# Loading of the first expert's units at the mixer-to-MoE boundary: slot order, separate loads for slots 14 and 15, and a new home for the router norm's parameters

A Trainium2 kernel in raw Bass, reviewed for correctness before it was run.

## The reference

~~~python
import math
import jax, jax.numpy as jnp
from jax import lax
import numpy as np
D_MODEL = 1024
BATCH = 1
SEQ = 256
DEPTH = 2
CHUNK = 64
Q_BLOCK = 128
HEAD_DIM = 64
N_HEADS_DIFF = 4
N_HEADS_SB = 4
N_HEADS_FOX = 4
DIFF_VDIM = 2 * HEAD_DIM
WIDTH_DIFF = N_HEADS_DIFF * DIFF_VDIM
WIDTH_SB = N_HEADS_SB * HEAD_DIM
WIDTH_FOX = N_HEADS_FOX * HEAD_DIM
N_BRANCH = 3
ROPE_THETA = 10000.0
N_EXPERTS = 8
TOP_K = 2
D_FF = 3584
ALPHA = (2 * DEPTH) ** 0.25
BETA = (8 * DEPTH) ** -0.25
N_DENSE = (DEPTH + 1) // 2
N_MOE = DEPTH // 2
SPLIT_SIZES = (
    N_HEADS_DIFF * 2 * HEAD_DIM,
    N_HEADS_DIFF * 2 * HEAD_DIM,
    WIDTH_DIFF,
    WIDTH_SB, WIDTH_SB, WIDTH_SB,
    WIDTH_FOX, WIDTH_FOX, WIDTH_FOX,
    N_HEADS_FOX,
    N_BRANCH * D_MODEL,
)
N_IN = sum(SPLIT_SIZES)
kernel_name = "hybrid_diff_stickbreak_fox_moe_deepnorm"
def layer_norm(x, g, b, eps=1e-5):
    xf = x.astype(jnp.float32)
    mu = jnp.mean(xf, axis=-1, keepdims=True)
    var = jnp.mean(jnp.square(xf - mu), axis=-1, keepdims=True)
    y = (xf - mu) * lax.rsqrt(var + eps) * g.astype(jnp.float32) + b.astype(jnp.float32)
    return y.astype(x.dtype)
def rms_norm(x, g, eps=1e-6):
    xf = x.astype(jnp.float32)
    y = xf * lax.rsqrt(jnp.mean(jnp.square(xf), axis=-1, keepdims=True) + eps) * g.astype(jnp.float32)
    return y.astype(x.dtype)
def rope(x, pos):
    half = x.shape[-1] // 2
    inv = ROPE_THETA ** (-jnp.arange(half, dtype=jnp.float32) / half)
    ang = pos[:, None] * inv[None, :]
    cos, sin = jnp.cos(ang), jnp.sin(ang)
    xf = x.astype(jnp.float32)
    x1, x2 = xf[..., :half], xf[..., half:]
    return jnp.concatenate([x1 * cos - x2 * sin, x2 * cos + x1 * sin], axis=-1).astype(x.dtype)
def _heads(t, n_heads, d):
    B, S, _ = t.shape
    return t.reshape(B, S, n_heads, d).transpose(0, 2, 1, 3)
def _merge_heads(o):
    B, H, S, d = o.shape
    return o.transpose(0, 2, 1, 3).reshape(B, S, H * d)
def _q_blocks(q):
    B, H, S, d = q.shape
    return q.reshape(B, H, S // Q_BLOCK, Q_BLOCK, d).transpose(2, 0, 1, 3, 4)
def _from_blocks(o):
    n, B, H, QB, d = o.shape
    return o.transpose(1, 2, 0, 3, 4).reshape(B, H, n * QB, d)
def diff_attention(q, k, v, lam):
    B, H, _, S, d = q.shape
    n_blk = S // Q_BLOCK
    k_chunk = jnp.arange(S) // CHUNK
    q_blk = q.reshape(B, H, 2, n_blk, Q_BLOCK, d).transpose(3, 0, 1, 2, 4, 5)
    scale = d ** -0.5
    def body(args):
        qb, i = args
        q_chunk = (i * Q_BLOCK + jnp.arange(Q_BLOCK)) // CHUNK
        mask = k_chunk[None, :] <= q_chunk[:, None]
        s = jnp.einsum('bhmqd,bhmkd->bhmqk', qb, k).astype(jnp.float32) * scale
        p = jax.nn.softmax(jnp.where(mask, s, -jnp.inf), axis=-1)
        w = p[:, :, 0] - lam * p[:, :, 1]
        return jnp.einsum('bhqk,bhkv->bhqv', w.astype(v.dtype), v)
    o = lax.map(body, (q_blk, jnp.arange(n_blk)))
    return o.transpose(1, 2, 0, 3, 4).reshape(B, H, S, v.shape[-1])
def stick_breaking_attention(q, k, v):
    B, H, S, d = q.shape
    n_blk = S // Q_BLOCK
    k_pos = jnp.arange(S)
    scale = d ** -0.5
    def body(args):
        qb, i = args
        q_pos = i * Q_BLOCK + jnp.arange(Q_BLOCK)
        mask = k_pos[None, :] < q_pos[:, None]
        z = jnp.einsum('bhqd,bhkd->bhqk', qb, k).astype(jnp.float32) * scale
        u = jnp.where(mask, jax.nn.softplus(z), 0.0)
        suffix = lax.cumsum(u, axis=u.ndim - 1, reverse=True) - u
        log_a = -jax.nn.softplus(-z) - suffix
        a = jnp.where(mask, jnp.exp(jnp.where(mask, log_a, -jnp.inf)), 0.0)
        return jnp.einsum('bhqk,bhkd->bhqd', a.astype(v.dtype), v)
    return _from_blocks(lax.map(body, (_q_blocks(q), jnp.arange(n_blk))))
def forgetting_attention(q, k, v, log_f):
    B, H, S, d = q.shape
    n_blk = S // Q_BLOCK
    k_pos = jnp.arange(S)
    scale = d ** -0.5
    F = jnp.cumsum(log_f, axis=-1)
    F_blk = F.reshape(B, H, n_blk, Q_BLOCK).transpose(2, 0, 1, 3)
    def body(args):
        qb, fq, i = args
        q_pos = i * Q_BLOCK + jnp.arange(Q_BLOCK)
        mask = k_pos[None, :] <= q_pos[:, None]
        s = jnp.einsum('bhqd,bhkd->bhqk', qb, k).astype(jnp.float32) * scale
        s = s + fq[..., :, None] - F[:, :, None, :]
        p = jax.nn.softmax(jnp.where(mask, s, -jnp.inf), axis=-1)
        return jnp.einsum('bhqk,bhkd->bhqd', p.astype(v.dtype), v)
    return _from_blocks(lax.map(body, (_q_blocks(q), F_blk, jnp.arange(n_blk))))
def token_mixers(h, layer, w_in, b_forget, lam_q1, lam_k1, lam_q2, lam_k2, diff_norm_g,
                 w_up_diff, w_up_sb, w_up_fox, w_out):
    B, S, D = h.shape
    pos = jnp.arange(S, dtype=jnp.float32)
    proj = h @ w_in
    offsets = [int(c) for c in np.cumsum(SPLIT_SIZES)[:-1]]
    (dq, dk, dv, sq, sk, sv, fq, fk, fv, f_logit, g_logit) = jnp.split(proj, offsets, axis=-1)
    dq = rope(dq.reshape(B, S, N_HEADS_DIFF, 2, HEAD_DIM).transpose(0, 2, 3, 1, 4), pos)
    dk = rope(dk.reshape(B, S, N_HEADS_DIFF, 2, HEAD_DIM).transpose(0, 2, 3, 1, 4), pos)
    lam_init = 0.8 - 0.6 * math.exp(-0.3 * layer)
    f32 = jnp.float32
    lam = (jnp.exp(jnp.sum(lam_q1.astype(f32) * lam_k1.astype(f32)))
           - jnp.exp(jnp.sum(lam_q2.astype(f32) * lam_k2.astype(f32))) + lam_init)
    o_diff = diff_attention(dq, dk, _heads(dv, N_HEADS_DIFF, DIFF_VDIM), lam)
    o_diff = _merge_heads(rms_norm(o_diff, diff_norm_g) * (1.0 - lam_init))
    o_sb = _merge_heads(stick_breaking_attention(
        _heads(sq, N_HEADS_SB, HEAD_DIM), _heads(sk, N_HEADS_SB, HEAD_DIM),
        _heads(sv, N_HEADS_SB, HEAD_DIM)))
    log_f = jax.nn.log_sigmoid(f_logit.astype(f32) + b_forget.astype(f32)).transpose(0, 2, 1)
    o_fox = _merge_heads(forgetting_attention(
        _heads(fq, N_HEADS_FOX, HEAD_DIM), _heads(fk, N_HEADS_FOX, HEAD_DIM),
        _heads(fv, N_HEADS_FOX, HEAD_DIM), log_f))
    gates = jax.nn.sigmoid(g_logit.reshape(B, S, N_BRANCH, D))
    merged = (gates[:, :, 0] * (o_diff @ w_up_diff)
              + gates[:, :, 1] * (o_sb @ w_up_sb)
              + gates[:, :, 2] * (o_fox @ w_up_fox))
    return merged @ w_out
def swiglu(h, w_gate, w_up, w_down):
    return (jax.nn.silu(h @ w_gate) * (h @ w_up)) @ w_down
def moe_ffn(h, w_router, b_router, w_gate, w_up, w_down):
    B, S, D = h.shape
    hf = h.reshape(B * S, D)
    logits = (hf @ w_router).astype(jnp.float32) + b_router.astype(jnp.float32)
    top_v, top_i = lax.top_k(logits, TOP_K)
    top_w = jax.nn.softmax(top_v, axis=-1)
    combine = jnp.sum(jax.nn.one_hot(top_i, N_EXPERTS, dtype=jnp.float32) * top_w[..., None], axis=1)
    combine = combine.astype(h.dtype)
    out = jnp.zeros_like(hf)
    for e in range(N_EXPERTS):
        out = out + combine[:, e:e + 1] * swiglu(hf, w_gate[e], w_up[e], w_down[e])
    return out.reshape(B, S, D)
def setup_inputs(seed: int = 0) -> dict:
    key = jax.random.key(seed)
    ks = jax.random.split(key, 32)
    f32 = jnp.float32
    n = lambda k, shape: jax.random.normal(k, shape, dtype=f32)
    D = D_MODEL
    col_scale = np.concatenate([
        np.full(SPLIT_SIZES[0] + SPLIT_SIZES[1], 1.0, np.float32),
        np.full(SPLIT_SIZES[2], BETA, np.float32),
        np.full(2 * WIDTH_SB, 1.0, np.float32), np.full(WIDTH_SB, BETA, np.float32),
        np.full(2 * WIDTH_FOX, 1.0, np.float32), np.full(WIDTH_FOX, BETA, np.float32),
        np.full(N_HEADS_FOX + N_BRANCH * D, 1.0, np.float32)])
    return {
        "x": n(ks[0], (BATCH, SEQ, D)),
        "ln_in_g": 1.0 + 0.05 * n(ks[1], (D,)),
        "ln_in_b": 0.02 * n(ks[2], (D,)),
        "w_in": n(ks[3], (DEPTH, D, N_IN)) * (D ** -0.5) * jnp.asarray(col_scale),
        "b_forget": 3.0 + 0.5 * n(ks[4], (DEPTH, N_HEADS_FOX)),
        "lam_q1": 0.1 * n(ks[5], (DEPTH, HEAD_DIM)),
        "lam_k1": 0.1 * n(ks[6], (DEPTH, HEAD_DIM)),
        "lam_q2": 0.1 * n(ks[7], (DEPTH, HEAD_DIM)),
        "lam_k2": 0.1 * n(ks[8], (DEPTH, HEAD_DIM)),
        "diff_norm_g": 1.0 + 0.05 * n(ks[9], (DEPTH, DIFF_VDIM)),
        "w_up_diff": n(ks[10], (DEPTH, WIDTH_DIFF, D)) * (WIDTH_DIFF ** -0.5) * BETA,
        "w_up_sb": n(ks[11], (DEPTH, WIDTH_SB, D)) * (WIDTH_SB ** -0.5) * BETA,
        "w_up_fox": n(ks[12], (DEPTH, WIDTH_FOX, D)) * (WIDTH_FOX ** -0.5) * BETA,
        "w_out": n(ks[13], (DEPTH, D, D)) * (D ** -0.5) * BETA,
        "ln_mix_g": 1.0 + 0.05 * n(ks[14], (DEPTH, D)),
        "ln_mix_b": 0.02 * n(ks[15], (DEPTH, D)),
        "ln_ffn_g": 1.0 + 0.05 * n(ks[16], (DEPTH, D)),
        "ln_ffn_b": 0.02 * n(ks[17], (DEPTH, D)),
        "w_gate_dense": n(ks[18], (N_DENSE, D, D_FF)) * (D ** -0.5),
        "w_up_dense": n(ks[19], (N_DENSE, D, D_FF)) * (D ** -0.5) * BETA,
        "w_down_dense": n(ks[20], (N_DENSE, D_FF, D)) * (D_FF ** -0.5) * BETA,
        "w_router": n(ks[21], (N_MOE, D, N_EXPERTS)) * (D ** -0.5),
        "b_router": 0.01 * n(ks[22], (N_MOE, N_EXPERTS)),
        "w_gate_moe": n(ks[23], (N_MOE, N_EXPERTS, D, D_FF)) * (D ** -0.5),
        "w_up_moe": n(ks[24], (N_MOE, N_EXPERTS, D, D_FF)) * (D ** -0.5) * BETA,
        "w_down_moe": n(ks[25], (N_MOE, N_EXPERTS, D_FF, D)) * (D_FF ** -0.5) * BETA,
    }
def reference(x, ln_in_g, ln_in_b, w_in, b_forget, lam_q1, lam_k1, lam_q2, lam_k2,
              diff_norm_g, w_up_diff, w_up_sb, w_up_fox, w_out, ln_mix_g, ln_mix_b,
              ln_ffn_g, ln_ffn_b, w_gate_dense, w_up_dense, w_down_dense, w_router,
              b_router, w_gate_moe, w_up_moe, w_down_moe):
    h = layer_norm(x, ln_in_g, ln_in_b)
    for l in range(DEPTH):
        y = token_mixers(h, l, w_in[l], b_forget[l], lam_q1[l], lam_k1[l], lam_q2[l],
                         lam_k2[l], diff_norm_g[l], w_up_diff[l], w_up_sb[l], w_up_fox[l],
                         w_out[l])
        h = layer_norm(ALPHA * h + y, ln_mix_g[l], ln_mix_b[l])
        if l % 2 == 0:
            j = l // 2
            y = swiglu(h, w_gate_dense[j], w_up_dense[j], w_down_dense[j])
        else:
            j = l // 2
            y = moe_ffn(h, w_router[j], b_router[j], w_gate_moe[j], w_up_moe[j], w_down_moe[j])
        h = layer_norm(ALPHA * h + y, ln_ffn_g[l], ln_ffn_b[l])
    return h
_drawn_inputs = setup_inputs
def setup_inputs(seed=0):
    import zlib
    import numpy as np
    out = dict(_drawn_inputs(seed))
    spreads = {}
    factors = {'b_forget': 63.664,
     'lam_q1': 7.364,
     'lam_k1': 2.983,
     'lam_q2': 5.02,
     'lam_k2': 6.701,
     'diff_norm_g': 8.0,
     'b_router': 23.538,
     'w_up_fox': 2.863}
    for name, (base, spread) in spreads.items():
        noise = np.random.default_rng([zlib.crc32(name.encode()), seed]).standard_normal(out[name].shape)
        drawn = base * np.exp(spread * noise) if base else spread * noise
        out[name] = __import__('jax').numpy.asarray(drawn.astype(out[name].dtype))
    for name, factor in factors.items():
        out[name] = (out[name] * factor).astype(out[name].dtype)
    return out
~~~

## The kernel before

This version passed the check below.

Parts that the change does not touch are left out, as marked.

~~~python
import math
from collections import namedtuple
from contextlib import ExitStack
import numpy as np
import concourse.bass as bass
from concourse import mybir
F32 = mybir.dt.float32
F32R = mybir.dt.float32r
I32 = mybir.dt.int32
ALU = mybir.AluOpType
ACT = mybir.ActivationFunctionType
AX = mybir.AxisListType.X
P = 128
D = 1024
SEQ = 256
DEPTH = 2
TILES = SEQ // P
KT = D // P
CHUNK = 64
HD = 64
N_EXP = 8
D_FF = 3584
FC = D_FF // 512
ALPHA = (2 * DEPTH) ** 0.25
QKV = 3072
NF = 4
LO_ROW = 96
NEG = -1e30
LAM_INIT = [0.8 - 0.6 * math.exp(-0.3 * l) for l in range(DEPTH)]
MIX_UNITS, ITEM_UNITS = 36, 42
MIX_BASE = [0, MIX_UNITS + ITEM_UNITS]
DENSE_BASE = MIX_UNITS
MOE_BASE = 2 * MIX_UNITS + ITEM_UNITS
U_F, U_GATE, U_UP, U_OUT = 12, 14, 26, 32
SLOTS_A, SLOTS = 7, 16
FIRST_SLOTS = (10, 11, 2, 3, 8, 9, 4, 5, 12, 13, 16, 17, 20, 21, 6, 7, 0, 1, 14, 15, 18, 19)
IN_CAT, IN_UPPER, IN_ACT = 20, 21, 18
RING = tuple(slot for slot in FIRST_SLOTS if slot < SLOTS)
LOOP_SLOTS = 14
HRING, MOE_HRING = 4, 3
KIND = "SSBSSBSS"
POS_RANK = [0, 7, 1, 6, 5, 2, 4, 3]
FIRST_EXPERT = N_EXP - 1
CAP = {"B": 128, "S": 64}
SEQUENCE = [(kind, position) for position, kind in enumerate(KIND)]
STATIC_ITEMS = len(SEQUENCE) - 1
ITEM_AT = [MOE_BASE + ITEM_UNITS * i for i in range(len(SEQUENCE))]
LOOP_BASE = ITEM_AT[STATIC_ITEMS]
LEVELS = 3
OVER, PLACES = 5, LEVELS * N_EXP
POSITIONS = 8 + OVER
Groups = namedtuple("Groups", "width units gate up down")
WHOLE = Groups([1024, 1024, 1024, 512], [4, 4, 4, 2], [0, 8, 20, 32], [4, 12, 24, 34], [16, 28, 36, 40])
SMALL_MIX = 1920
RT = 824
GROUPS = [("diff", 1), ("sb", 1), ("fox", 1), ("diff", 0), ("sb", 0), ("fox", 0)]
BANK = [2, 2, 4, 2, 4, 2]
Q_BLK = {"diff": 0, "sb": 8, "fox": 12}
K_BLK = {"diff": 4, "sb": 10, "fox": 14}
CAT_OFF = {"diff": 0, "sb": 512, "fox": 768}
FREED_BY = [0, 1, 1, 2, 3, 4]
ROUNDS_BEFORE = [0, 2, 4, 6, 7, 8]
ROUNDS = 9
JOB = [(0, 0, 2), (0, 1, 3), (1, 0, 4), (1, 1, 5)]
HEADS_JOB = [(1, 0, 4), (1, 1, 5), (0, 0, 2), (0, 1, 4)]
MERGED_JOB = [(0, 0, 6), (1, 0, 7), (0, 1, 4), (1, 1, 5)]
LATE_JOB = [(0, 0, 4), (0, 1, 5), (1, 0, 6), (1, 1, 7)]
SCATTER_BANKS = (4, 5, 6, 7)
COLS = {}
N_CONST = 0
# ... lines 71 to 76 left out
PARAM_LOADS = 6
def mix_words(k):
    if U_F <= k < U_GATE:
        return 4 * NF
    return 1024 if U_UP <= k < U_OUT and (k - U_UP) % 3 else 2048
def constants():
    c = np.zeros((P, N_CONST), np.float32)
# ... lines 84 to 106 left out
    put("cos", np.concatenate([np.tile(cos[P * t:P * t + P], (1, 2)) for t in range(TILES)], 1))
# ... lines 108 to 111 left out
def mixer_stream(w_in, w_up_diff, w_up_sb, w_up_fox, w_out):
    stream = np.zeros((DEPTH, MIX_UNITS, P, 2048), w_in.dtype)
    def put(k, w, r0, r1, c0, c1):
        part = w[:, r0:r1, c0:c1].reshape(DEPTH, -1, P, c1 - c0).transpose(0, 2, 1, 3)
        stream[:, k, :, 0:mix_words(k)] = part.reshape(DEPTH, P, -1)
    for hk in range(2):
        r = 512 * hk
# ... lines 119 to 128 left out
def item_stream(w_gate, w_up, w_down):
# ... lines 130 to 150 left out
    return pairs.reshape(n, ITEM_UNITS // 2, P, 4096)
def slot_of(g):
    if g < MOE_BASE:
        return g % SLOTS_A
    if g >= LOOP_BASE:
        g = LOOP_BASE - SLOTS + (g - LOOP_BASE) % LOOP_SLOTS
    k = g - MOE_BASE
    return FIRST_SLOTS[k] if k < len(FIRST_SLOTS) else RING[(k - len(FIRST_SLOTS)) % SLOTS]
LAST_PARAMS = slot_of(LOOP_BASE - SLOTS + LOOP_SLOTS)
SLOT_USES = {}
PREVIOUS_IN_SLOT = {}
for _g in range(LOOP_BASE + ITEM_UNITS):
    _before = [x for x in range(_g) if slot_of(x) == slot_of(_g)][-1:]
    PREVIOUS_IN_SLOT[_g] = _before[0] if _before else None
    SLOT_USES[_g] = 1 + (SLOT_USES[_before[0]] if _before else 0)
USES_PER_ITEM = ITEM_UNITS // LOOP_SLOTS
PAIR_USES = {}
for _g in range(MOE_BASE, LOOP_BASE + ITEM_UNITS, 2):
    PAIR_USES[_g] = PAIR_USES[_g + 1] = 1 + sum(slot_of(x) == slot_of(_g) for x in range(MOE_BASE, _g, 2))
SPLIT_UNITS = [g for g in range(LOOP_BASE + ITEM_UNITS)
               if g < MOE_BASE or SEQUENCE[max(i for i, a in enumerate(ITEM_AT) if a <= g)][0] != "S"]
PIECES = 4
IN_PIECES = [0] + [ITEM_AT[i] for i, (_kind, _) in enumerate(SEQUENCE) if _kind == "B"]
SPLIT_INDEX = {_g: _q + (PIECES - 1) * sum(_p <= _g for _p in IN_PIECES) for _q, _g in enumerate(SPLIT_UNITS)}
F_PART = {_b + U_F + _hk: _hk for _b in MIX_BASE for _hk in range(2)}
FULL_UNITS = [g for g in SPLIT_UNITS if g not in F_PART]
FULL_MIX = MOE_BASE - len(F_PART)
HI_SLOT = {_g: _q % HRING if _g < MOE_BASE else (2, 3, 1)[(_q - FULL_MIX) % MOE_HRING]
           for _q, _g in enumerate(FULL_UNITS)}
HI_BEFORE = {_g: ([x for x in FULL_UNITS[:_q] if HI_SLOT[x] == HI_SLOT[_g]] or [None])[-1]
             for _q, _g in enumerate(FULL_UNITS)}
HI_LAST = [max(x for x in FULL_UNITS if x < MOE_BASE and HI_SLOT[x] == s) for s in range(HRING)]
for _g, _hk in F_PART.items():
    HI_BEFORE[_g] = ([x for x in F_PART if x < _g and F_PART[x] == _hk] or [None])[-1]
def build(nc, x, consts, ln_in, w_mix, b_forget, lam_qk, diff_g,
          ln_mix, ln_ffn, w_router, b_router, w_item, out):
    with ExitStack() as ctx:
        cursor = [18 * 1024]
# ... lines 189 to 235 left out
        q_stage = at("q_stage", [P, 2, TILES, 512], F32, p_at)
        ln_gb = at("ln_gb", [P, 2, D], F32, p_at)
        hd_hi = at("hd_hi", [P, KT, SEQ], F32R, qkT_at)
        hd_lo = at("hd_lo", [P, KT, SEQ], F32R, qkT_at + KT * SEQ * 4)
# ... lines 240 to 251 left out
        lo_b = at("lo_b", [P, SLOTS - SLOTS_A - 1, 2048], F32R, ring_b_at)
        x_rt = at("x_rt", [P, KT, SEQ], F32, act_at)
        centred = at("centred", [P, D], F32, act_at + KT * SEQ * 4)
        cursor[0] = act_at
        x_hi = place("x_hi", [P, KT, P], F32R)
        x_lo = place("x_lo", [P, KT, P], F32R)
        hid_hi = place("hid_hi", [P, KT, P], F32R)
        hid_lo = place("hid_lo", [P, KT, P], F32R)
        cursor[0] = shared_at
        rt = place("rt", [P, RT])
        sig_at = cursor[0]
        sig = place("sig", [P, 1024])
        hid_at = cursor[0]
        hid = place("hid", [P, 1024])
        d_at = cursor[0]
        d_hi = place("d_hi", [P, D], F32R)
        d_lo = at("d_lo", [P, D], F32R, hid_at)
        d_end = at("d_end", [P, D], F32, d_at)
        hidT = at("hidT", [P, 6, P], F32, d_at)
        prod = at("prod", [P, 512], F32, sig_at + 512 * 4)
        scat = place("scat", [P, TILES, P], F32R)
        gath = place("gath", [P, TILES, P])
        x_small = at("x_small", [P, KT, 64], F32, cst_at + COLS["tri"][0] * 4)
        assert cursor[0] <= ring_b_at, (cursor[0], ring_b_at)
        assert ln_at + 8192 <= ring_b_at + 8192, (ln_at, ring_b_at)
        def raw(slot):
            if slot == IN_CAT:
                return raw_cat[:, :]
            if slot == IN_UPPER:
                return raw_upper[:, :]
            if slot >= IN_ACT:
                return raw_act[:, slot - IN_ACT, :]
            if slot >= SLOTS:
                return raw_x[:, slot - SLOTS, :]
            return raw_a[:, slot, :] if slot <= SLOTS_A else raw_b[:, place_in_b(slot), :]
        def raw_pair(slot):
            if slot >= SLOTS:
# ... lines 289 to 307 left out
        def kept(n):
            a = used[0]
            used[0] += n
            return small[:, a:a + n]
        lamq = scratch(DEPTH * 4 * HD).rearrange("p (l m d) -> p l m d", l=DEPTH, m=4)
        diffg = scratch(P)
        bfc = scratch(DEPTH)[0:NF, :]
        diffg2 = scratch(DEPTH * P).rearrange("p (l f) -> p l f", l=DEPTH)
        lam_s = scratch(2)
        lam_e = scratch(2)
# ... lines 318 to 368 left out
        ftab = tab[:, 4, :]
        ov = tab[:, 5, 0:N_EXP]
        inc = route(PLACES)
        exc = route(PLACES)
        ov2 = route(PLACES)
        over_vals = route(5 * PLACES).rearrange("p (r b) -> p r b", r=5)
        osel = prod[:, 512 - OVER * PLACES:512].rearrange("p (a b) -> p a b", a=OVER)
        pair_gt, pair_eq = (prod[:, 128 * k:128 * k + 128].rearrange("p (t a b) -> p t a b", t=TILES, a=N_EXP) for k in range(2))
        assert rused[0] <= RT, rused[0]
        itab = ctx.enter_context(nc.sbuf_tensor("itab", [P, 16], I32))
        w_rt = ctx.enter_context(nc.sbuf_tensor("w_rt", [P, KT, N_EXP], F32))
        ps = ctx.enter_context(nc.psum_tensor("ps", [P, 8, 512], F32))
        def sem(name):
            return ctx.enter_context(nc.semaphore(name))
        s_raw = [sem(f"raw_loaded_{s}") for s in range(SLOTS_A)]
        s_pair = [sem(f"pair_loaded_{s}") for s in range(SLOTS // 2 + 2)]
        s_in_cat = sem("unit_in_cat_loaded")
        s_in_upper = sem("unit_in_upper_loaded")
        s_last = [sem(f"block_{j}_of_last_unit_loaded") for j in range(2)]
        s_hi = sem("hi_split")
        s_lo = sem("lo_split")
        s_used = sem("unit_used")
        s_cst = sem("const_loaded")
        s_par = sem("params_loaded")
        s_x = [sem(f"x_loaded_{t}") for t in range(TILES)]
        s_id = sem("ident_loaded")
        s_gbf = sem("first_ln_params_loaded")
        s_gb = sem("ln_params_loaded")
        s_gbl = sem("last_ln_params_loaded")
        s_lnd = sem("ln_params_used")
        s_h = sem("h_ready")
        s_tp = sem("transposed")
        s_tph = sem("transposed_hi")
        s_tpl = sem("transposed_lo")
        s_y = sem("first_tile_summed")
        s_rv = sem("variance_ready")
        s_rr = sem("root_ready")
# ... lines 406 to 471 left out
        s_passed = sem("waits_passed")
        s_out = sem("output_stored")
        def norm_done(norm, t, half):
            return (norm * TILES + t) * 2 + half + 1
        def hold(eng, semaphore, value):
            eng.wait_ge(semaphore, value)
            eng.sem_inc(s_passed, 1)
        FIRST_BANKS = (4, 5)
        WHOLE_UNIT = (slice(0, 2048),)
        UNIT_PIECES = tuple(slice(2048 // PIECES * piece, 2048 // PIECES * (piece + 1)) for piece in range(PIECES))
        BIG = [k != "S" for k, _ in SEQUENCE]
        def bigs_before(i):
            return sum(BIG[:i])
        def arrival(g):
            if g < MOE_BASE:
                return s_raw[slot_of(g)], 16 * SLOT_USES[g]
            if slot_of(g) in (IN_CAT, IN_UPPER):
                return s_in_cat if slot_of(g) == IN_CAT else s_in_upper, 16
            return s_pair[slot_of(g) // 2], 16 * PAIR_USES[g]
        class Item:
            def __init__(self, i, turn=None):
                self.turn = turn
                self.big = BIG[i]
                self.n = i if turn is None else turn + i
                kind, position = SEQUENCE[i]
                self.col = position if turn is None else turn + position
                self.of = WHOLE
                self.bigs = bigs_before(i)
                self.smalls = i - self.bigs if turn is None else turn + (i - self.bigs)
                self.at = ITEM_AT[i]
            def unit(self, k):
                return self.at + k if self.turn is None else self.turn * ITEM_UNITS + (self.at + k)
            def split(self, k):
                return SPLIT_INDEX[self.at + k]
            def arrival(self, k):
                semaphore, n = arrival(self.at + k)
                if self.turn is None:
# ... lines 509 to 517 left out
            def next_split(self):
                return Item(self.n + 1) if not self.big and self.x_big() else None
            def split_from(self):
                return 3 if self.turn is None and self.n and Item(self.n - 1).next_split() else 0
            def next_col(self):
                return SEQUENCE[self.n + 1][1] if self.turn is None else self.col + 1
            def x_big(self):
                return self.turn is None and BIG[self.n + 1]
        def sums(bank, n):
            if n <= 512:
# ... lines 528 to 550 left out
        def _(sp):
            def load(g, src):
                slot, before = slot_of(g), PREVIOUS_IN_SLOT[g]
                if before is not None:
                    sp.wait_ge(s_used, before + 1)
                sp.dma_start(raw(slot)[:, 0:src.shape[-1]], src).then_inc(s_raw[slot], 16)
            def load_pair(g, src):
                slot, before = slot_of(g), PREVIOUS_IN_SLOT[g + 1]
                if before is not None:
                    sp.wait_ge(s_used, before + 1)
                elif slot <= SLOTS_A:
                    sp.wait_ge(s_used, HI_LAST[0] + 1)
                elif slot == 10:
                    sp.wait_ge(s_pv, DEPTH * 6)
                    sp.wait_ge(s_rms, DEPTH * 2)
                elif slot == 8:
                    sp.wait_ge(s_used, MIX_BASE[DEPTH - 1] + U_OUT)
                elif slot == 16:
                    sp.wait_ge(s_used, max(HI_LAST[2:4]) + 1)
                elif slot == IN_ACT:
                    sp.wait_ge(s_lg, 1)
                else:
                    sp.wait_ge(s_mrg, DEPTH * 4)
                    if slot == 14:
                        sp.wait_ge(s_lnd, 2 * DEPTH)
                sp.dma_start(raw_pair(slot), src).then_inc(s_pair[slot // 2], 16)
            def first_load(k):
                load(k, w_mix[0, k, :, 0:mix_words(k)])
            sp.dma_start(h[:, 0, :], x[0, 0:P]).then_inc(s_x[0], 16)
            sp.dma_start(ident, consts[:, 0:P]).then_inc(s_id, 16)
            sp.dma_start(h[:, 1, :], x[0, P:2 * P]).then_inc(s_x[1], 16)
            sp.dma_start(ln_gb[:], ln_in.rearrange("(o m) d -> o m d", o=1).to_broadcast([P, 2, D])).then_inc(s_gbf, 16)
            for k in range(4):
                first_load(k)
            sp.dma_start(cst[:, P:N_CONST], consts[:, P:N_CONST]).then_inc(s_cst, 16)
            for l in range(DEPTH):
                for k in range(0 if l else 4, MIX_UNITS):
                    load(MIX_BASE[l] + k, w_mix[l, k, :, 0:mix_words(k)])
                if l == 0:
                    for k in range(ITEM_UNITS):
                        load(DENSE_BASE + k, w_item[0, k // 2, :, k % 2 * 2048:k % 2 * 2048 + 2048])
            def load_one(slot, landed):
                k = FIRST_SLOTS.index(slot)
                sp.dma_start(raw(slot), w_item[1 + FIRST_EXPERT, k // 2, :, k % 2 * 2048:k % 2 * 2048 + 2048]).then_inc(landed, 16)
            for k in range(0, ITEM_UNITS, 2):
                slot = slot_of(ITEM_AT[0] + k)
                if slot == IN_CAT:
                    sp.wait_ge(s_tp, turned_by(4 * DEPTH - 2, 3))
                    load_one(IN_CAT, s_in_cat)
                    continue
                load_pair(ITEM_AT[0] + k, w_item[1 + FIRST_EXPERT, k // 2])
                if slot == 0 and k < len(FIRST_SLOTS):
                    sp.wait_ge(s_used, HI_LAST[1] + 1)
                    load_one(IN_UPPER, s_in_upper)
            hold(sp, s_tab, 1)
            for i in range(1, STATIC_ITEMS):
                e = sp.value_load(itab[0:1, SEQUENCE[i][1]:SEQUENCE[i][1] + 1], min_val=0, max_val=N_EXP - 1)
                for k in range(0, ITEM_UNITS, 2):
                    load_pair(ITEM_AT[i] + k, w_item[bass.ds(e + 1, 1), k // 2].rearrange("a p n -> p (a n)"))
            hold(sp, s_tab, 2)
            n = sp.value_load(itab[0:1, 0:1], min_val=1, max_val=1 + OVER)
            with sp.Fori(0, n) as j:
                e = sp.value_load(itab[0:1, bass.ds(j + SEQUENCE[STATIC_ITEMS][1], 1)], min_val=0, max_val=N_EXP - 1)
                for k in range(0, ITEM_UNITS - 2, 2):
                    slot = slot_of(LOOP_BASE + k)
                    hold(sp, s_used, j * ITEM_UNITS + (LOOP_BASE + k + 1 - LOOP_SLOTS + 1))
                    sp.dma_start(raw_pair(slot), w_item[bass.ds(e + 1, 1), k // 2].rearrange("a p n -> p (a n)")).then_inc(s_pair[slot // 2], 16)
                k = ITEM_UNITS - 2
                slot = slot_of(LOOP_BASE + k)
                hold(sp, s_used, j * ITEM_UNITS + (LOOP_BASE + k + 1 - LOOP_SLOTS + 1))
                src = w_item[bass.ds(e + 1, 1), k // 2, :, 0:2048]
                sp.dma_start(raw(slot), src.rearrange("a p n -> p (a n)")).then_inc(s_pair[slot // 2], 16)
                for j in range(2):
                    src = w_item[bass.ds(e + 1, 1), k // 2, :, 2048 + 1024 * j:3072 + 1024 * j]
                    sp.dma_start(raw(slot + 1)[:, 1024 * j:1024 * j + 1024], src.rearrange("a p n -> p (a n)")).then_inc(s_last[j], 16)
            for t in range(TILES):
                for half in range(2):
                    cols = slice(512 * half, 512 * half + 512)
                    sp.wait_ge(s_h, norm_done(2 * DEPTH, t, half))
                    sp.dma_start(out[0, t * P:t * P + P, cols], h[:, t, cols]).then_inc(s_out, 16)
            sp.wait_ge(s_out, 16 * 2 * TILES)
        @block.gpsimd
        def _(pool):
            pool.wait_ge(s_raw[3], 16)
            pool.dma_start(lamq, lam_qk.rearrange("(o l) m d -> o l m d", o=1).to_broadcast([P, DEPTH, 4, HD])).then_inc(s_par, 16)
            for l in range(DEPTH):
                pool.dma_start(bfc[:, l:l + 1], b_forget[l:l + 1].rearrange("o f -> f o")).then_inc(s_par, 16)
            pool.dma_start(diffg2, diff_g.rearrange("(o l) f -> o l f", o=1).to_broadcast([P, DEPTH, P])).then_inc(s_par, 16)
            pool.dma_start(b_rt, b_router.to_broadcast([P, N_EXP])).then_inc(s_par, 16)
            pool.dma_start(w_rt[:], w_router[0].rearrange("(k p) e -> p k e", p=P)).then_inc(s_par, 16)
            for l in range(DEPTH):
                pool.wait_ge(s_tpl, l * 16 + 8)
                pool.dma_start(ln_gb[:], ln_mix[l:l + 1].to_broadcast([P, 2, D])).then_inc(s_gb, 16)
                pool.wait_ge(s_gm, l * 6 + 2)
                for t in range(TILES):
                    nc.gpsimd.tensor_tensor(cat[:, t, 0:512], gates[:, t, 0, 0:512], gates[:, t, 1, 0:512], ALU.add).then_inc(s_pch, 1)
                if l == 0:
                    pool.wait_ge(s_lnd, 2)
                    pool.dma_start(ln_gb[:], ln_ffn[l:l + 1].to_broadcast([P, 2, D])).then_inc(s_gb, 16)
            pool.wait_ge(s_used, LOOP_BASE)
            pool.dma_start(ln_gb_last[:], ln_ffn[DEPTH - 1:DEPTH].to_broadcast([P, 2, D])).then_inc(s_gbl, 16)
        @block.scalar
        def _(act):
            link_count = [0]
            def link(ins):
                link_count[0] += 1
                ins.then_inc(s_ach, 1)
                act.wait_ge(s_ach, link_count[0])
            def split(g, n=2048):
                slot = slot_of(g)
                act.wait_ge(*arrival(g))
                if HI_BEFORE[g] is not None:
# ... lines 663 to 681 left out
            def transposed_hi(job, hi, steps=range(4), layout=JOB):
                for step in steps:
                    t, half, bank = layout[step]
                    src = ps[:, bank, :]
                    if layout is HEADS_JOB and half:
                        src = cat[:, t, 512:1024]
                        act.wait_ge(s_pve, job // 4 * 6 + (3 if t else 6))
# ... lines 689 to 891 left out
            def item(it, before=None, split_from=0, residual=None):
                def splits(first, last, of=it):
                    for k in range(first, last + 1):
                        if of is None or not of.big:
                            return
                        slot = slot_of(of.at + k)
                        act.wait_ge(*of.arrival(k))
                        act.wait_ge(s_used, of.hi_free(k))
# ... lines 900 to 952 left out
            def first_split(piece):
                cols = slice(512 * piece, 512 * piece + 512)
                act.wait_ge(*arrival(0))
                nc.scalar.activation(w_upper(0)[:, cols], raw(slot_of(0))[:, cols], ACT.Copy).then_inc(s_hi, 1)
            act.wait_ge(s_idle, 1)
            ready_root()
# ... lines 959 to 974 left out
            def residual():
                act.wait_ge(s_used, ITEM_AT[0] + FIRST_SLOTS.index(IN_CAT) + 1)
                nc.scalar.activation(cat[:], h[:], ACT.Copy, scale=ALPHA).then_inc(s_res, 1)
            item(Item(0), residual=residual)
# ... lines 979 to 993 left out
        def _(dve):
# ... lines 995 to 999 left out
            def split(g, n=2048):
                slot = slot_of(g)
                dve.wait_ge(s_hi, SPLIT_INDEX[g] + 1)
                nc.vector.tensor_tensor(w_lo(slot)[:, 0:n], raw(slot)[:, 0:n],
# ... lines 1004 to 1015 left out
            def statistics(src, t, b):
                link(nc.vector.bn_stats(bst[:, t, b, :], src[:, t, 512 * b:512 * b + 512]))
            def normalise(src, t, gb):
                link(nc.vector.bn_aggr(mv[:, t, :], bst[:, t].rearrange("p c m -> p (c m)")))
                nc.vector.tensor_scalar(rv[:, 0:1], mv[:, t, 1:2], 1e-5, 0.25, ALU.add, ALU.mult).then_inc(s_rv, 1)
# ... lines 1021 to 1029 left out
            sums_seen = [0]
            def normalise_sums(t, gb, into):
                halves = [slice(0, 512), slice(512, 1024)]
                link(nc.vector.tensor_scalar(minus_mean[:, t:t + 1], half_sums[:, 2 * t:2 * t + 1], half_sums[:, 2 * t + 1:2 * t + 2],
# ... lines 1034 to 1045 left out
            def boundary_norm(n, params, arrive, turned, between=None, behind=None):
                for half in range(2):
                    arrive(0, half)
                dve.wait_ge(*params)
                normalise_sums(0, ln_gb, lambda cols: cat[:, 0, cols])
                if between:
                    between()
                    for half in range(2):
                        turned(half)
                for half in range(2):
                    arrive(1, half)
                if not between:
                    for half in range(2):
                        turned(half)
                normalise_sums(1, ln_gb, lambda cols: cat[:, 1, cols])
                turned(2)
                turned(3)
                behind()
                dve.wait_ge(s_h, norm_done(n, TILES - 1, 1))
                dve.sem_inc(s_lnd, 1)
            def router_norm(arrive, params):
                for half in range(2):
                    arrive(0, half)
                    statistics(h, 0, half)
                dve.wait_ge(*params)
                normalise(h, 0, ln_gb)
                for half in range(2):
                    arrive(1, half)
                normalise_sums(1, ln_gb, lambda cols: centred[:, cols])
                step = 3
                dve.wait_ge(s_tp, turned_by(7, step))
                nc.vector.tensor_copy(x_rt[:, 4:8, P:2 * P], ps[:, LATE_JOB[step][2], :].rearrange("p (k n) -> p k n", k=4)).then_inc(s_rtv, 1)
                dve.wait_ge(s_h, norm_done(3, TILES - 1, 1))
                dve.sem_inc(s_lnd, 1)
            def add_sums(bank, ready, summed=None):
                def arrive(t, half):
                    dve.wait_ge(*ready(t, half))
                    part_h = h[:, t, 512 * half:512 * half + 512]
                    total = {"accum_out": summed[:, 2 * t + half:2 * t + half + 1]} if summed is not None else {}
                    link(nc.vector.scalar_tensor_tensor(part_h, part_h, ALPHA, ps[:, bank(t, half), :], ALU.mult, ALU.add, **total))
                return arrive
            def transposed_lo(job, hi, lo, steps=range(4), layout=JOB):
                for step in steps:
                    t, half, bank = layout[step]
                    dve.wait_ge(s_tph, job * 4 + (step + 1))
                    part = (slice(None), slice(4 * half, 4 * half + 4), slice(t * P, t * P + P))
                    src = cat[:, t, 512:1024] if layout is HEADS_JOB and half else ps[:, bank, :]
                    nc.vector.tensor_tensor(lo[part], src.rearrange("p (k n) -> p k n", k=4),
                                            hi[part].bitcast(F32), ALU.subtract).then_inc(s_tpl, 1)
            def mixer(l):
# ... lines 1096 to 1098 left out
                def rope(cc):
                    dve.wait_ge(s_used, nb + (2 * cc + 2))
                    for t in range(TILES):
# ... lines 1102 to 1104 left out
                        def table(name, hh):
                            a = COLS[name][0] + HD * t + HD // 2 * hh
                            return cst[:, a:a + HD // 2].unsqueeze(1).to_broadcast([P, 8, HD // 2])
                        for hh in range(2):
                            nc.vector.tensor_tensor(dst[:, :, hh, :], src[:, :, hh, :], table("cos", hh), ALU.mult)
# ... lines 1110 to 1138 left out
                def group_first(g):
# ... lines 1140 to 1143 left out
                    mask = c("m" + kind)[:, SEQ - keys:SEQ]
                    mask3 = mask.unsqueeze(1).to_broadcast([P, m, keys])
                    z = scores_of(g)
                    def halves(a):
# ... lines 1148 to 1182 left out
                def group_last(g):
# ... lines 1184 to 1190 left out
                    if kind == "diff":
                        link(nc.vector.tensor_scalar(rsum[:, 4:8], rsum[:, 4:8], neg_lam, None, ALU.mult))
                    ins = nc.vector.tensor_tensor(b3, b3, rsum[:, 0:m].unsqueeze(2).to_broadcast([P, m, keys]), ALU.mult)
                    if kind == "diff":
                        link(ins)
                        ins = nc.vector.tensor_tensor(b3[:, 0:4, :], b3[:, 0:4, :], b3[:, 4:8, :], ALU.add)
                    ins.then_inc(s_w, 1)
                def rms(g, meanwhile=None):
# ... lines 1199 to 1207 left out
                    refine(4, rn[:, 0:4])
                    link(nc.vector.tensor_tensor(o3, o3, rn[:, 0:4].unsqueeze(2).to_broadcast([P, 4, P]), ALU.mult))
                    nc.vector.tensor_tensor(o3, o3, diffg.unsqueeze(1).to_broadcast([P, 4, P]), ALU.mult).then_inc(s_rms, 1)
                group_first(0)
                forget_sums()
# ... lines 1213 to 1228 left out
                group_last(5)
                rms(3, lambda: transposed_lo(l * 4 + 1, hd_hi, hd_lo, (0, 1), HEADS_JOB))
                split(nb + U_UP + 2, words(U_UP + 2))
                transposed_lo(l * 4 + 1, hd_hi, hd_lo, (2, 3), HEADS_JOB)
# ... lines 1233 to 1267 left out
                def summed(t, half):
                    return (s_used, nb + (U_OUT + 2 + half + 1)) if t else (s_y, 4 * l + half + 1)
                adds = add_sums(lambda t, half: 2 * half + t, summed, half_sums)
                if l == 0:
                    boundary_norm(1, (s_gb, 16), adds,
                         lambda step: transposed_lo(3, act_hi, act_lo, (step,), LATE_JOB), None, lambda: split(nb + U_OUT + 6))
                else:
                    router_norm(adds, (s_gb, 48))
            def dense():
                def splits(first, last):
# ... lines 1278 to 1312 left out
                def summed(t, half):
                    return (s_used, DENSE_BASE + ITEM_UNITS) if t else (s_y, 2 + half + 1)
                boundary_norm(2, (s_gb, 32), add_sums(lambda t, half: 4 + 2 * t + half, summed, half_sums),
                     lambda step: transposed_lo(4, act_hi, act_lo, (step,)),
                     lambda: splits(6 * FC + 1, 6 * FC + 1), lambda: splits(6 * FC + 2, 6 * FC + 2))
            def copy_down_lo(it):
                for half in range(2):
# ... lines 1320 to 1339 left out
            def column(table, col):
                if isinstance(col, int):
                    return lambda t: table[:, t, col:col + 1]
                return lambda t: table[:, t, bass.ds(col, 1)]
            def item(it, before=None, split_from=0, lists=None):
                def splits(first, last, of=it):
                    for k in range(first, last + 1):
                        if of is None or not of.big:
                            return
                        slot = slot_of(of.at + k)
                        parts = WHOLE_UNIT if k else UNIT_PIECES
                        for piece, cols in enumerate(parts):
# ... lines 1352 to 1385 left out
                splits_to(0)
                if lists and lists[0]:
                    lists[0]()
                splits_to(1)
# ... lines 1390 to 1392 left out
                splits_to(2)
                if lists and lists[1]:
                    lists[1]()
                splits_to(3)
                hidden(0)
                splits_to(4)
                if lists and lists[2]:
                    lists[2]()
                splits_to(5)
# ... lines 1402 to 1410 left out
                splits_to(7)
                if lists and lists[3]:
                    lists[3]()
                splits_to(8)
                hidden(1)
                splits_to(9)
                if lists and lists[4]:
                    lists[4]()
                splits_to(10)
# ... lines 1420 to 1438 left out
            def first_split(piece):
                cols = slice(512 * piece, 512 * piece + 512)
                dve.wait_ge(s_hi, piece + 1)
                nc.vector.tensor_tensor(w_lo(slot_of(0))[:, cols], raw(slot_of(0))[:, cols],
                                        w_upper(0)[:, cols].bitcast(F32), ALU.subtract).then_inc(s_lo, 1)
            def first_normalise(t):
                halves = [slice(0, 512), slice(512, 1024)]
                for cols in halves:
                    ins = nc.vector.scalar_tensor_tensor(h[:, t, cols], h[:, t, cols], mv[:, t, 0:1], ln_gb[:, 0, cols],
                                                         ALU.subtract, ALU.mult)
                link(ins)
                for cols in halves:
                    nc.vector.scalar_tensor_tensor(h[:, t, cols], h[:, t, cols], rn[:, t:t + 1], ln_gb[:, 1, cols],
                                                   ALU.mult, ALU.add).then_inc(s_h, 1)
            for t in range(TILES):
# ... lines 1454 to 1471 left out
            dve.wait_ge(s_h, norm_done(0, TILES - 1, 1))
            dve.sem_inc(s_lnd, 1)
            split(2)
            dve.wait_ge(s_cst, 16)
# ... lines 1476 to 1484 left out
            def wide(a):
                return a.to_broadcast(e16)
            dve.wait_ge(s_lg, 1)
            link(nc.vector.tensor_tensor(logits, ps[:, 0:TILES, 0:N_EXP], b_rt.unsqueeze(1).to_broadcast(e16), ALU.add))
            other, own = logits.unsqueeze(2).to_broadcast(e288), logits.unsqueeze(3).to_broadcast(e288)
            lower = c("lower").rearrange("p (a b) -> p a b", a=N_EXP).unsqueeze(1).to_broadcast(e288)
            nc.vector.tensor_tensor(pair_gt, other, own, ALU.is_gt)
# ... lines 1492 to 1597 left out
        def _(pe):
# ... lines 1599 to 1627 left out
            def turn_norm(norm, t, layout=JOB):
                transposes(lambda t, half: pe.wait_ge(s_h, norm_done(norm, t, half)), h, (2 * t, 2 * t + 1), layout)
            def turn_half(norm, t, half, layout):
                transposes(lambda t, half: pe.wait_ge(s_h, norm_done(norm, t, half)), h, (2 * t + half,), layout)
            def first_units(norm, turned, g, layout=JOB):
                if layout is LATE_JOB:
# ... lines 1634 to 1665 left out
            def mixer(l):
# ... lines 1667 to 1834 left out
                for b in range(3):
                    pe.wait_ge(s_gm, l * 6 + (b + 1))
                    if b == 2:
                        transposes(lambda t, half: pe.wait_ge(s_mrg, l * 4 + 2), cat, (0, 1), MERGED_JOB)
                    up_wait(1, b)
                    for t in range(TILES):
# ... lines 1841 to 1850 left out
                unit_tile(g, 0, 2, range(0, 4), 512, act_hi, act_lo, True, False)
                transposes(lambda t, half: pe.wait_ge(s_mrg, l * 4 + 4), cat, (2, 3), MERGED_JOB)
                unit_tile(g, 1, 3, range(0, 4), 512, act_hi, act_lo, True, False).then_inc(s_used, 1)
                pe.wait_ge(s_tpl, l * 16 + 12)
# ... lines 1855 to 2090 left out
def kernel(**inputs):
# ... lines 2092 to 2114 left out
    for name, value in sent.items():
        value = _np.ascontiguousarray(value)
        arrays[f"in_{name}"] = value
        args.append(nc.dram_tensor(f"in_{name}", value.shape, _mybir.dt.from_np(value.dtype), kind="ExternalInput").ap())
    args.append(nc.dram_tensor("out_h", (1, SEQ, D), F32, kind="ExternalOutput").ap())
# ... lines 2120 to 2123 left out
~~~

## The change

The change lets slot 14 receive weights of the first expert as soon as layer 1's attention has finished, instead of after the router norm. To free it, layer 1's mixer-norm parameters move from `ln_gb` to `ln_gb_router`, over the still unused `hid` and `d_hi`. Slots 14 and 15 move up to units 10 and 11 of the first item. Slot 14 is loaded alone right after the first pair under its own semaphore `s_in_14`, and slot 15 follows once the gates are merged.

~~~diff
--- before.py
+++ after.py
@@ -32,9 +32,9 @@
 DENSE_BASE = MIX_UNITS
 MOE_BASE = 2 * MIX_UNITS + ITEM_UNITS
 U_F, U_GATE, U_UP, U_OUT = 12, 14, 26, 32
 SLOTS_A, SLOTS = 7, 16
-FIRST_SLOTS = (10, 11, 2, 3, 8, 9, 4, 5, 12, 13, 16, 17, 20, 21, 6, 7, 0, 1, 14, 15, 18, 19)
+FIRST_SLOTS = (10, 11, 2, 3, 8, 9, 4, 5, 12, 13, 14, 15, 16, 17, 20, 21, 6, 7, 0, 1, 18, 19)
 IN_CAT, IN_UPPER, IN_ACT = 20, 21, 18
 RING = tuple(slot for slot in FIRST_SLOTS if slot < SLOTS)
 LOOP_SLOTS = 14
 HRING, MOE_HRING = 4, 3
@@ -266,8 +266,9 @@
         d_at = cursor[0]
         d_hi = place("d_hi", [P, D], F32R)
         d_lo = at("d_lo", [P, D], F32R, hid_at)
         d_end = at("d_end", [P, D], F32, d_at)
+        ln_gb_router = at("ln_gb_router", [P, 2, D], F32, hid_at)
         hidT = at("hidT", [P, 6, P], F32, d_at)
         prod = at("prod", [P, 512], F32, sig_at + 512 * 4)
         scat = place("scat", [P, TILES, P], F32R)
         gath = place("gath", [P, TILES, P])
@@ -383,8 +384,9 @@
         s_raw = [sem(f"raw_loaded_{s}") for s in range(SLOTS_A)]
         s_pair = [sem(f"pair_loaded_{s}") for s in range(SLOTS // 2 + 2)]
         s_in_cat = sem("unit_in_cat_loaded")
         s_in_upper = sem("unit_in_upper_loaded")
+        s_in_14 = sem("first_unit_in_14_loaded")
         s_last = [sem(f"block_{j}_of_last_unit_loaded") for j in range(2)]
         s_hi = sem("hi_split")
         s_lo = sem("lo_split")
         s_used = sem("unit_used")
@@ -486,8 +488,10 @@
             if g < MOE_BASE:
                 return s_raw[slot_of(g)], 16 * SLOT_USES[g]
             if slot_of(g) in (IN_CAT, IN_UPPER):
                 return s_in_cat if slot_of(g) == IN_CAT else s_in_upper, 16
+            if slot_of(g) == 14 and PAIR_USES[g] == 1:
+                return s_in_14, 16
             return s_pair[slot_of(g) // 2], 16 * PAIR_USES[g]
         class Item:
             def __init__(self, i, turn=None):
                 self.turn = turn
@@ -570,10 +574,8 @@
                 elif slot == IN_ACT:
                     sp.wait_ge(s_lg, 1)
                 else:
                     sp.wait_ge(s_mrg, DEPTH * 4)
-                    if slot == 14:
-                        sp.wait_ge(s_lnd, 2 * DEPTH)
                 sp.dma_start(raw_pair(slot), src).then_inc(s_pair[slot // 2], 16)
             def first_load(k):
                 load(k, w_mix[0, k, :, 0:mix_words(k)])
             sp.dma_start(h[:, 0, :], x[0, 0:P]).then_inc(s_x[0], 16)
@@ -597,9 +599,14 @@
                 if slot == IN_CAT:
                     sp.wait_ge(s_tp, turned_by(4 * DEPTH - 2, 3))
                     load_one(IN_CAT, s_in_cat)
                     continue
+                if slot == 14:
+                    load_one(15, s_pair[14 // 2])
+                    continue
                 load_pair(ITEM_AT[0] + k, w_item[1 + FIRST_EXPERT, k // 2])
+                if k == 0:
+                    load_one(14, s_in_14)
                 if slot == 0 and k < len(FIRST_SLOTS):
                     sp.wait_ge(s_used, HI_LAST[1] + 1)
                     load_one(IN_UPPER, s_in_upper)
             hold(sp, s_tab, 1)
@@ -639,9 +646,9 @@
             pool.dma_start(b_rt, b_router.to_broadcast([P, N_EXP])).then_inc(s_par, 16)
             pool.dma_start(w_rt[:], w_router[0].rearrange("(k p) e -> p k e", p=P)).then_inc(s_par, 16)
             for l in range(DEPTH):
                 pool.wait_ge(s_tpl, l * 16 + 8)
-                pool.dma_start(ln_gb[:], ln_mix[l:l + 1].to_broadcast([P, 2, D])).then_inc(s_gb, 16)
+                pool.dma_start((ln_gb_router if l else ln_gb)[:], ln_mix[l:l + 1].to_broadcast([P, 2, D])).then_inc(s_gb, 16)
                 pool.wait_ge(s_gm, l * 6 + 2)
                 for t in range(TILES):
                     nc.gpsimd.tensor_tensor(cat[:, t, 0:512], gates[:, t, 0, 0:512], gates[:, t, 1, 0:512], ALU.add).then_inc(s_pch, 1)
                 if l == 0:
@@ -1067,12 +1074,12 @@
                 for half in range(2):
                     arrive(0, half)
                     statistics(h, 0, half)
                 dve.wait_ge(*params)
-                normalise(h, 0, ln_gb)
+                normalise(h, 0, ln_gb_router)
                 for half in range(2):
                     arrive(1, half)
-                normalise_sums(1, ln_gb, lambda cols: centred[:, cols])
+                normalise_sums(1, ln_gb_router, lambda cols: centred[:, cols])
                 step = 3
                 dve.wait_ge(s_tp, turned_by(7, step))
                 nc.vector.tensor_copy(x_rt[:, 4:8, P:2 * P], ps[:, LATE_JOB[step][2], :].rearrange("p (k n) -> p k n", k=4)).then_inc(s_rtv, 1)
                 dve.wait_ge(s_h, norm_done(3, TILES - 1, 1))
~~~

## The check

The check is the build for the chip, then a run in the instruction-level simulator with its race detector on. The run must end, and the outputs must be finite and agree with the reference within bounds. The ways it can end:

A. it passes
B. a data race: two accesses to the same memory (SBUF, PSUM or DRAM) that nothing orders, a PSUM bank conflict among them
C. a semaphore race: a wait that different increments can meet, or an increment or clear that is not ordered with a wait and can change what the wait sees
D. deadlock or hang: instructions wait on each other for ever, whether the build finds the cycle, the simulator stops, or the run times out
E. NaN or inf turns up in an output or on the way
F. wrong values: finite, but they differ from the reference by more than the check allows
G. a read of memory that was never written or still holds another tile's data, or an access out of bounds
H. the build refuses the kernel: no space, an operand or instruction that the hardware rules do not allow, or a check of the builder such as low-precision accumulation
I. the chip stops the program with an error

## The review, before the run

**`ln_gb_router`.** It covers `hid_at` to `hid_at + 8192`, which is exactly `hid` plus `d_hi`. `prod` ends at `hid_at`, and `scat` starts after `d_hi`, so neither overlaps. Pool writes it after `pool.wait_ge(s_tpl, l * 16 + 8)`, when the heads are transposed. The vector engine reads it after `(s_gb, 48)`, and the three parameter loads still add up to 48. The next writers visible are the MoE items, after routing. What the mixer keeps at `shared_at` is not shown; attention scratch would be dead by then.

**First load of slot 14.** `load_one(14, s_in_14)` follows the slot 10 pair, which waited for `s_pv` 12 and `s_rms` 4. `ln_gb` and `q_stage` are both 8 KiB at `p_at`, and the old `s_lnd` guard fits slot 14 lying there. Dropping that guard is sound once the router norm no longer reads `ln_gb`.

**First load of slot 15.** It comes after slot 12's load in SP order, so `s_mrg` 8 has been seen. `arrival` gives unit 10 `(s_in_14, 16)` and unit 11 `(s_pair[7], 16)`, which matches.

**Residual.** `FIRST_SLOTS.index(IN_CAT)` moves from 12 to 14. Both units belong to the same up group (12 to 15), so no new cycle is apparent.

**Loop slots.** `RING[14:16]` becomes 0, 1, so the loop uses the other fourteen and `LAST_PARAMS` becomes 0 instead of 14. The wait for `LOOP_BASE` still covers it. The address of `ln_gb_last` is in an omitted part; a formula valid only for the upper ring would break the build.

**Least trust: the SP loop over item 0.** It runs `for k in range(0, ITEM_UNITS, 2)`, so k goes to 40, not only through the 22 first slots. The new branch is:

`if slot == 14:` / `load_one(15, s_pair[14 // 2])` / `continue`

It has no `k < len(FIRST_SLOTS)` condition, although the neighbouring `slot == 0` branch has one. The new `RING` is (10, 11, 2, 3, 8, 9, 4, 5, 12, 13, 14, 15, 6, 7, 0, 1). At k = 32, `slot_of` gives `RING[(32 - 22) % 16] = RING[10] = 14`, so the branch fires a second time.

Three things follow at k = 32:

- `load_one(15, ...)` computes `FIRST_SLOTS.index(15) = 11` and loads unit 11 again. Units 32 and 33, the gate weights of the last group, are never loaded for this item.
- `load_one` has no wait. The right load would wait for `s_used >= MOE_BASE + 12`, the end of unit 11. SP's latest wait is the one at k = 30 for slot 13's earlier unit 9, `s_used >= MOE_BASE + 10`. The second DMA into slot 15 is therefore unordered with TensorE's read of unit 11. It is also unordered with the first DMA into that slot, since the Trainium skill's DMA page says that two DMAs on one queue are not ordered in their writes.
- The extra 16 brings `s_pair[7]` to 32, which is what units 32 and 33 wait for. Nothing hangs. TensorE would multiply with unit 10's data in slot 14 and unit 11's in slot 15, so expert 7 is wrong even without the race.

The same DMA shares `s_pair[7]` with the first one without any wait between them. The wait for 16 on unit 11 can then be met by increments of either, a hazard the same skill page describes. The memory conflict arises when the DMA writes, before its completion increment, so a data race is the likelier first report. If the detector missed both, wrong values would follow.

**Remaining loads.** Items 1 to 6 use `load_pair` with its `PREVIOUS_IN_SLOT` wait, and `PAIR_USES` stays consistent with the increments. The dynamic loop's `hold` values are unaffected by which slots the ring names.

Chances: A 0.02, B 0.55, C 0.15, D 0.02, E 0.01, F 0.16, G 0.02, H 0.06, I 0.01.

Forecast: B

## The result

The version failed with a data race.

~~~text
RaceCondition: Single-core race (core 0)
WRITE(raw_b_80) without proper synchronization with prior op READ(raw_b_80) which is PE instruction #3444, but this WRITE is only synchronized with PE instructions through #3439. The current op is SDMA packets on HWDGE queue of SP (qSPDynamicHW) engines 0,1,2,3,4,5,6,7,8,9,10,11,12,13,14,15 (#137 on engine 0).
Prior Instruction I-8251 :  PE Matmult wait:S[pair_loaded_7]>=16 out=[dt.float32@ps_set:[[4096, 64], [1, 512]]] in=[dt.float32@raw_b_80_set+2048:[[16384, 128], [1, 512]], dt.float32@x_small_99_set+384:[[512, 128], [1, 64]]] start_tensor_calc=False stop_tensor_calc=False tile_size=(128, 64) tile_position=(0, 0) 
Current Instruction I-366 :  SP DMACopy out=[dt.float32@raw_b_80_set+2048:[[16384, 128], [1, 2048]]] in=[dt.float32@in_w_item_set+90703872:[[4096, 128], [1, 2048]]] queue=qSPDynamicHW mode=Copy oob_is_err=True cce_op=AluOpType.bypass single_packet=False ant_dge_precooked=True  update:S[pair_loaded_7]+=16
  F
~~~

## The repair

A later version passed the same check. Against the failing version:

~~~diff
--- before.py
+++ after.py
@@ -594,19 +594,19 @@
             def load_one(slot, landed):
                 k = FIRST_SLOTS.index(slot)
                 sp.dma_start(raw(slot), w_item[1 + FIRST_EXPERT, k // 2, :, k % 2 * 2048:k % 2 * 2048 + 2048]).then_inc(landed, 16)
             for k in range(0, ITEM_UNITS, 2):
                 slot = slot_of(ITEM_AT[0] + k)
                 if slot == IN_CAT:
                     sp.wait_ge(s_tp, turned_by(4 * DEPTH - 2, 3))
                     load_one(IN_CAT, s_in_cat)
                     continue
-                if slot == 14:
+                if slot == 14 and k < len(FIRST_SLOTS):
                     load_one(15, s_pair[14 // 2])
                     continue
                 load_pair(ITEM_AT[0] + k, w_item[1 + FIRST_EXPERT, k // 2])
                 if k == 0:
                     load_one(14, s_in_14)
                 if slot == 0 and k < len(FIRST_SLOTS):
                     sp.wait_ge(s_used, HI_LAST[1] + 1)
                     load_one(IN_UPPER, s_in_upper)
             hold(sp, s_tab, 1)
~~~

## Why

The fault is the new branch in the SP engine's loop over the first expert's units:

`if slot == 14:` / `load_one(15, s_pair[14 // 2])` / `continue`

It is meant for k = 10, the first time slot 14 comes up, since slot 14's own first unit is loaded earlier by `load_one(14, s_in_14)`. But the loop runs to k = 40, and beyond the 22 entries of `FIRST_SLOTS` the slots come from `RING`. In the new order `RING[10]` is 14, and k = 32 gives `(32 - 22) % 16 = 10`. So the branch also fires at k = 32.

There `load_one` computes `FIRST_SLOTS.index(15) = 11` and loads unit 11 into slot 15 once more. It contains no wait. At k = 30 SP passed `load_pair` for slots 12 and 13, whose last earlier unit is 9, so it waited for `s_used` to reach `MOE_BASE + 10`. That orders SP behind the use of units up to 9, not of units 10 and 11.

The message agrees in these numbers:

- The DMA's source offset is 90703872. One item is 21 × 128 × 4096 = 11010048 words, so item 8 starts at 88080384. The remainder 2623488 is 5 × 524288 + 2048, which is pair 5, second half: unit 11, not unit 32 or 33.
- The earlier read waits for `S[pair_loaded_7]>=16` and takes `x_small` at +384 = 6 × 64, K block 6. Unit 11 is the fourth unit of the gate group at 8, with two K blocks per unit, so it holds blocks 6 and 7. The read is at the start of the unit.
- Both accesses are at `raw_b_80_set+2048`, one slot of 2048 words into the tensor.
- The write is ordered behind PE through #3439 and conflicts with #3444. Four matmuls for unit 10 (two K blocks, two column halves) fit the gap. The PE code is left out, so this is only a fit.

The two loads of slot 15 share source and destination. The k = 10 load cannot be the one reported, because the read waits for `pair_loaded_7`, and SP issues the k = 32 load later. The reported DMA is the second.

Because source and destination repeat, the racing write puts back the bytes already there. The greater damage is what the `continue` skips: `load_pair` for units 32 and 33. The extra 16 still brings `s_pair[7]` to 32, which is what those units wait for. PE would therefore go on, with units 10 and 11 in place of the last gate group. The simulator stopped at the race, so the resulting wrong values are not run.

The repair is one condition: `if slot == 14 and k < len(FIRST_SLOTS):`. At k = 32 control now reaches `load_pair`. It finds unit 11 as `PREVIOUS_IN_SLOT[g + 1]`, waits for `s_used >= MOE_BASE + 12`, and loads units 32 and 33 into slots 14 and 15. `s_pair[7]` reaches 16 with the first load of slot 15 and 32 with this pair load, as `PAIR_USES` expects. This cures the fault: the ordering is restored and the missing data is loaded.

The repair leaves `ln_gb_router`, the dropped `s_lnd` wait, `s_in_14` and the new `FIRST_SLOTS` order as they were. Since that version passes, none of them fails the check on its own.

The second load also shared `s_pair[7]` with the first without a wait between them. The evidence does not settle whether the detector would have objected to that too.

## On a chip

Yes, by the code: the first item, on expert 7, would use the weights of units 10 and 11 where units 32 and 33 belong, and the waits for those units would still be met, so the output would be wrong and nothing in the code shown would report it. The reported write itself repeats the bytes already in slot 15 and would probably do little. The Trainium skill's DMA page adds that two DMAs in flight on one semaphore can satisfy a wait before the first has fully landed. No chip run is shown.

## The review in hindsight

The forecast was right. The deciding step was to run the SP loop past the 22 first slots with the new ring: "`slot_of` gives `RING[(32 - 22) % 16] = RING[10] = 14`, so the branch fires a second time." The comparison with the neighbouring `slot == 0` branch, which has the `k < len(FIRST_SLOTS)` condition, pointed to the same place and is the repair. Placing SP's latest wait at `MOE_BASE + 10` told which read would be unprotected.

One thing was left unsaid. The review found that unit 11 is loaded again into the slot that holds it, but did not conclude that the racing bytes are identical. It did say that expert 7 is wrong even without the race; the identical bytes would have shown as well that the reported write is not what corrupts the result, but the units never loaded.

The suspicion over `ln_gb_last` and `LAST_PARAMS` came to nothing: the repaired version passes with the same ring.

## What to carry to other kernels

When a loop gets a special case keyed on a slot number, list every trip on which that slot recurs, including the trips after the order wraps into a ring. A helper meant for first use that has no wait leaves the ordering to its caller, so for each later trip check which wait covers the last use of the slot. Where the special case skips the normal load, check that the skipped data is loaded elsewhere: here the stray load still raised the semaphore to the expected count, so the wait on that semaphore would not have exposed the loss.
